# A change to a kernel

A Trainium2 kernel in raw Bass. Each change is traced through the code before it is run; then its result is given, and at the end why.

## The inputs

From the reference program:

~~~python
D_MODEL = 1024
BATCH = 1
SEQ = 512
DEPTH = 2
DEC_BATCH = 8
DEC_SEQ = 8
PAST_LEN = 256
PAGE_SIZE = 128
N_A = DEPTH // 2
N_B = DEPTH - N_A
CONV_W = 31
N_HEADS = 16
N_KV = 4
GROUP = N_HEADS // N_KV
HEAD_DIM = D_MODEL // N_HEADS
KV_W = N_KV * HEAD_DIM
Q_W = N_HEADS * HEAD_DIM
L_CMP = 32
STRIDE = 16
CMP_R = L_CMP // STRIDE
CMP_HID = 2 * HEAD_DIM
L_SEL = 64
TOP_N = 16
WINDOW = 512
Q_BLK = 128
D_FF = (8 * D_MODEL + 3 * 256 - 1) // (3 * 256) * 256
N_MOD = 6 * DEPTH + 4
EPS = 1e-6
FORCE = 1e3
NEG = -1e30
kernel_name = 'yoco_conformer_nsa_decoder_step'
~~~

The reference program's inputs, by name, type and shape:

~~~text
x_prompt: float32 [1, 512, 1024]
x_sample: float32 [8, 8, 1024]
cache_kv: float32 [20, 128, 4, 4, 64]
page_table: int32 [8, 2]
state_win: float32 [8, 256, 2, 4, 64]
state_conv: float32 [1, 8, 30, 1024]
c_prompt: float32 [1, 1024]
c_sample: float32 [8, 1024]
w_ada: float32 [1024, 16384]
b_ada: float32 [16384]
norm_g: float32 [2, 2, 1024]
conv_w_pw1: float32 [1, 1024, 2048]
conv_b_pw1: float32 [1, 2048]
conv_w_dw: float32 [1, 31, 1024]
conv_b_dw: float32 [1, 1024]
conv_ln_g: float32 [1, 1024]
conv_ln_b: float32 [1, 1024]
conv_w_pw2: float32 [1, 1024, 1024]
ffn_w_up: float32 [2, 1024, 5632]
ffn_w_down: float32 [2, 2816, 1024]
kv_norm_g: float32 [1024]
w_kv: float32 [1024, 1536]
w_cmp1: float32 [2, 32, 64, 128]
w_cmp2: float32 [2, 128, 64]
pe_cmp: float32 [2, 32, 64]
nsa_w_in: float32 [1, 1024, 1072]
nsa_w_o: float32 [1, 1024, 1024]
final_norm_g: float32 [1024]
~~~

## The kernel

This version passes the check below. Parts that the changes do not touch are left out, as marked.

~~~python
from contextlib import ExitStack
import concourse.bass as bass
from concourse import mybir
F32 = mybir.dt.float32
F32R = mybir.dt.float32r
I32 = mybir.dt.int32
ACT = mybir.ActivationFunctionType
ALU = mybir.AluOpType
AX = mybir.AxisListType
P = 128
D = 1024
DC = D // P
TP = 512
NB, NT = 8, 8
TS = NB * NT
T = TP + TS
HT = T // 2
CW = 31
# ... lines 19 to 21 left out
NH, NKV, G, HD = 16, 4, 4, 64
LC, ST = 32, 16
NCP = (TP - LC) // ST + 1
PAST = 256
NCS = (PAST + NT - LC) // ST + 1
PG = 128
NPG = PAST // PG
EPS = 1e-6
SCALE = HD ** -0.5
NKS = PAST + TS
FAR = 1e32
SLOPES = [2.0 ** (-8.0 * (h + 1) / NH) for h in range(NH)]
R_NG, R_B1, R_BDW, R_LNG, R_LNB, R_KVG, R_FING, R_PE, R_END = 0, 32, 48, 56, 64, 72, 80, 88, 120
NORMS = [(R_NG, 0, 1), (R_NG + 8, 3, 4), (R_KVG, 12, 13), (R_NG + 16, 6, 7), (R_NG + 24, 9, 10), (R_FING, 14, 15)]
STAT_OF = [0, 1, 2, 2, 3, 4]
GATES = [2, 5, 5, 8, 11, 11]
UNITS = []
for _j in range(DC):
    UNITS += [("pw1", 0, DC, _j * P, P), ("pw1", 0, DC, D + _j * P, P)]
# ... lines 41 to 46 stand in the diff
        for p in range(FHC):
            out += [(f"up{layer}", 0, DC, hf * FH + p * P, P), (f"up{layer}", 0, DC, FF + hf * FH + p * P, P)]
        out += [(f"down{layer}", hf * FH, FHC, m * P, P) for m in range(DC)]
    return out
# ... lines 51 to 55 left out
UNITS += [("in", 0, DC, _m * P, P) for _m in range(DC)] + [("in", 0, DC, D, 3 * NH)]
# ... lines 57 to 62 left out
STEPS = (CW + 3) // 4
RING = 3
LOOP_PAIRS = 3
LOOPS = FHC // LOOP_PAIRS
assert 2 * LOOP_PAIRS % RING == 0
STRIP = 512
N_STRIP = 16 * D // STRIP
# ... lines 70 to 77 stand in the diff
SMP_FRONT = [2, 6, 7, 9, 10, 11, 12, 13]
SMP_BACK = [3, 8, 8, 10, 12, 12, 14, 15]
def KVI(n):
    return PROMPTS[n]
# ... lines 82 to 140 left out
def build(nc, a, o, c):
    ctx = ExitStack()
    with ctx:
        sems = {}
        def S(name):
            if name not in sems:
                sems[name] = ctx.enter_context(nc.semaphore(name))
            return sems[name]
        base = [(nc.sbuf_base + 31) // 32 * 32]
        def at(name, shape, off, dt=F32):
            return nc.alloc_sbuf_tensor_at(name, shape, dt, offset=off)
        def place(name, shape, dt=F32):
# ... lines 153 to 166 left out
        sqb = at("sqb", [P, DC, T], rH)
# ... lines 168 to 173 left out
        u_s = at("u_s", [P, DC, CW - 1 + NT, NB], rF + DC * (CW - 1 + TP) * 4)
        y = at("y", [P, DC, T], rF + (DC * (CW - 1 + TP) + DC * NB * (CW - 1 + NT)) * 4)
        assert DC * (CW - 1 + TP) + DC * NB * (CW - 1 + NT) + DC * T <= 2 * FHC * T
        us4 = at("us4", [P, 4, (CW - 1 + NT) * NB], rF + (DC * (CW - 1 + TP) + DC * NB * (CW - 1 + NT) + DC * T) * 4)
        assert (DC * (CW - 1 + TP) + DC * NB * (CW - 1 + NT) + DC * T + 4 * NB * (CW - 1 + NT)) <= 2 * FHC * T
        rows0 = at("rows0", [P, 5, P], rF + DC * (CW - 1 + TP) * 4 + DC * NB * (CW - 1 + NT) * 4)
# ... lines 180 to 217 left out
        assert o3 + 1312 <= rA + RING_ADA * 4 * STRIP * 4
# ... lines 219 to 230 left out
        r = at("r", [P, T], rR2)
        oTs = at("oTs", [P, DC, TS], rR2)
        rMu = region(T * 4)
        mu = at("mu", [P, T], rMu)
# ... lines 235 to 240 stand in the diff
        stage = at("stage", [P, 2, D], rG)
        P2 = at("P2", [P, 8, 2 * NKV, TP // 16], rG)
        vc_s = at("vc_s", [NCS, NB, NKV, HD], rG)
        taps4 = at("taps4", [P, 2, 4, STEPS, 32], rG)
        ident = place("ident", [P, P])
        ones = place("ones", [P, P])
        vT = place("vT", [P, R_END])
        wdT = place("wdT", [P, CW * DC])
# ... lines 249 to 252 left out
        sel = place("sel", [P, 1 + NB])
        sel32 = place("sel32", [P, 32])
        wd4 = place("wd4", [P, 4, STEPS, DC])
        peb = place("peb", [P, 2])
        acoef = place("acoef", [P, DC, 1 + NB])
        epst = place("epst", [P, 1])
# ... lines 259 to 261 left out
        tmask = place("tmask", [P, NT])
# ... lines 263 to 270 left out
        assert base[0] <= nc.sbuf_usable_end, (base[0], nc.sbuf_usable_end)
        ps = ctx.enter_context(nc.psum_tensor("ps", [P, 8, 512], F32))
        def tile(u, w=P):
            s = 2 * (u % RING)
            return ps[0:w, s:s + 2, 0:HT]
# ... lines 276 to 282 stand in the diff
        stats0 = ps[:, 4:6, 0:HT]
        raw_in = [S(f"raw_in{i}") for i in range(RING)]
        hi_ready, lo_ready = S("hi_ready"), S("lo_ready")
        tile_done, tile_free = S("tile_done"), S("tile_free")
        ada_in = [S(f"ada_in{i}") for i in range(3)]
        ada_used, ada_row, ada_tr, ada_ev = S("ada_used"), S("ada_row"), S("ada_tr"), S("ada_ev")
# ... lines 289 to 294 left out
        def load_unit(sp, u, shift=0):
            name, r0, K, c0, w = UNITS[u]
            slot = u % RING
            src = W[name][r0:r0 + K * P, :].rearrange("(c p) n -> p c n", p=P)
            sp.dma_start(raw[:, slot, 0:K, 0:w], src[:, :, bass.ds(c0 + shift, w)]).then_inc(raw_in[slot], 16)
        def load_ada(sp, n):
            if n >= RING_ADA:
                sp.wait_ge(ada_used, n - RING_ADA + 1)
            c0, k0 = n // 2 * STRIP, n % 2 * 4
            sp.dma_start(ada[:, n % RING_ADA], wada[:, k0:k0 + 4, c0:c0 + STRIP]).then_inc(ada_in[n % RING_ADA], 16)
        SPLIT_AHEAD = 3
# ... lines 306 to 310 left out
        win_rows = a["state_win"].rearrange("b (q e) t h d -> b q e (t h d)", e=2)
# ... lines 312 to 314 left out
        wss = o["win_sample"].rearrange("b s t h d -> b s (t h d)")
        CMP_PLAN = {0: [], 1: [], 2: [("bias", 0), ("turn", 0), ("turn", 1)], 3: [("turn", 2), ("turn", 3)],
# ... lines 317 to 324 left out
                mine = [b for b in range(NB) if TURN[("s_oturn", b, 0)] % 2 == par]
                if mine:
                    turned(eng, ("s_oturn", mine[-1], 0))
        block = ctx.enter_context(nc.Block())
# ... lines 329 to 357 stand in the diff
                load_ada(sp, n_ada)
                n_ada += 1
            u_next = RING
            for u in range(U_PW2):
                sp.wait_ge(lo_ready, u_next - RING + 1)
                load_unit(sp, u_next)
                u_next += 1
                for _k in range(2 * STRIP_PLAN[u]):
# ... lines 366 to 371 stand in the diff
                    sp.wait_ge(lo_ready, u_next - RING + 1)
                    load_unit(sp, u_next)
                    u_next += 1
            for layer in range(2):
                if layer:
                    plain(U_WO)
                    for b in range(NB):
                        if b < 2:
                            sp.wait_ge(tile_done, U_WO)
                        elif b == 2:
                            sp.wait_ge(S("gs_dve"), 2)
                            sp.wait_ge(S("pt_pe"), TURN[("p_gates", 0, 0)] + 1)
                        else:
                            sp.wait_ge(S("s_pv"), b - 2)
                        for pg in range(NPG):
                            page = sp.value_load(pgt[0:1, b * NPG + pg:b * NPG + pg + 1], min_val=0,
                                                 max_val=a["cache_kv"].shape[0] - 1)
                            n = PG // 2
                            sp.dma_start(Cs[b % 3][pg * n:(pg + 1) * n],
                                         page_rows[bass.ds(page, 1), :, :, 512:1024].rearrange("n q e f -> (n q) e f"))\
                                .then_inc(S(f"s_in{b % 3}"), 16)
                        sp.dma_start(Cw[b % 3][:], win_rows[b]).then_inc(S(f"s_in{b % 3}"), 16)
                    sp.wait_ge(S("s_pv"), NB)
                    plain(U_WO + RING)
                for hf in range(2):
# ... lines 397 to 399 left out
                    with sp.Fori(0, LOOPS) as i:
                        for k in range(n):
                            sp.wait_ge(lo_ready, i * n + (u0 + k - RING + 1))
# ... lines 403 to 407 left out
        def _(pool):
            def load_rows(bk):
                if bk >= 5:
                    pool.wait_ge(S("xi_pe"), bk - 4)
# ... lines 412 to 415 left out
                else:
                    src = a["state_conv"].rearrange("l b t d -> (l b t) d")[120 * (bk - 5):120 * (bk - 4), :]
                pool.dma_start(rows_in(bk), src).then_inc(S(f"xi_in{ROW_BUF[bk]}"), 16)
            for bk in range(5):
                load_rows(bk)
            nc.gpsimd.memset(ones[:], 1.0).then_inc(S("const"), 1)
            nc.gpsimd.memset(epst[:], EPS).then_inc(S("const"), 1)
            nc.gpsimd.memset(cpad[:], 0.0).then_inc(S("const"), 1)
            nc.gpsimd.memset(u_p[:, :, 0:CW - 1], 0.0).then_inc(S("const"), 1)
            for bk in range(5, 7):
                load_rows(bk)
            pool.dma_start(pgt[:], a["page_table"].rearrange("b n -> (b n)").unsqueeze(0)).then_inc(S("pg_in"), 16)
            nc.gpsimd.memset(wd4[:], 0.0).then_inc(S("wd4"), 1)
            pool.wait_ge(S("xi_pe"), 7)
            pool.wait_ge(S("wd4"), 1)
            nc.gpsimd.memset(us4[96:P, :, (CW - 4 + NT) * NB:], 0.0).then_inc(S("wd4"), 1)
            pool.wait_ge(S("wd4"), 2)
            pool.wait_ge(S("vec_dve"), 4 + 16)
            for j in range(DC):
                if j >= 2:
# ... lines 436 to 453 stand in the diff
            pool.dma_start(distc[:], c["distc"]).then_inc(S("cb_in"), 16)
            pool.dma_start(maskc[:], c["maskc"]).then_inc(S("cb_in"), 16)
            pool.dma_start(tmask[:], c["tmask"]).then_inc(S("cb_in"), 16)
            pool.dma_start(tabc[:], c["tabc"]).then_inc(S("cb_in"), 16)
# ... lines 458 to 478 left out
            pool.wait_ge(S("st_ck"), sums_done(2))
            pool.dma_start(dist[:], c["dist"]).then_inc(S("dist_in"), 16)
            pool.wait_ge(S("hp_pe"), 3)
            pool.wait_ge(tile_free, U_KV + 10)
            for par in range(2):
                pool.dma_start(Ksw[64 * par:64 * par + 64], kvT[64 - 64 * par:128 - 64 * par, 0:4, 0:TP]).then_inc(S("ksw_in"), 16)
            for tb in range(5):
# ... lines 486 to 490 left out
                else:
                    pool.dma_start(kvs, stage[0:TS, 0, :]).then_inc(S("kv_out0"), 16)
                    pool.wait_ge(S("rt_ev"), 5 * tb + 5)
                    for b in range(NB):
                        pool.dma_start(wss[b, PAST:PAST + NT, :], winst[NT * b:NT * b + NT, 0, :]).then_inc(S("win_out"), 16)
# ... lines 496 to 522 left out
            pool.wait_ge(S("thru"), 32)
        @block.scalar
        def _(act):
            A = nc.scalar.activation
            def split_hi(u, ub=None):
# ... lines 528 to 537 left out
                    act.wait_ge(tile_done, i * n + (u - RING + 1))
                A(wh[:, u % RING, 0:K, 0:w], raw[:, u % RING, 0:K, 0:w], ACT.Copy).then_inc(hi_ready, 1)
            def strip_out(s_, turned):
                if s_ is not None:
# ... lines 542 to 548 stand in the diff
                        q = 4 * turned + k
                        A(mods[:, q, :], ps[:, 7, 16 * k:16 * k + 9], ACT.Identity, bias=badaT[:, q:q + 1]).then_inc(ada_ev, 1)
            def root(st):
                act.wait_ge(S("st_tb"), st)
                A(scrap[:], epst[:], ACT.Sqrt).then_inc(S("st_tb"), 1)
                act.wait_ge(S("st_ck"), sums_done(st))
                A(halves(r[:]), stats if st else stats0, ACT.Sqrt, scale=1.0 / D, bias=epst[:]).then_inc(S("st_rms"), 1)
            def square(st, m):
                act.wait_ge(x_upd, DC * {1: 0, 2: 2, 3: 3, 4: 5}[st] + m + 1)
                if m >= 2:
                    act.wait_ge(S("st_add"), 6 * (st - 1) + max(m - 2, 1))
                A(t2[:, m % 2, :], x[:, m, :], ACT.Square).then_inc(S("st_sq"), 1)
            def norm_hi(k):
                sh = NORMS[k][1]
                if k == 3:
                    act.wait_ge(tile_done, U_IN)
                if k < 5:
                    act.wait_ge(S("n_s"), 3 * k + 3)
                    A(Hh[:, :, TP:T], fs[:], ACT.Copy).then_inc(S("n_hi"), 1)
                for cc in range(DC):
                    act.wait_ge(S("n_t"), DC * k + cc + 1)
# ... lines 570 to 575 stand in the diff
            act.wait_ge(S("const"), 4)
            A(cpad[:, :, 0:1 + NB], ps[:, 6, 0:72].rearrange("p (b k) -> p k b", k=DC), ACT.Copy).then_inc(S("vec_act"), 1)
            def block_out(bk):
                act.wait_ge(S("xi_pe"), bk + 1)
                n = xi_rows[bk]
                src = ps[:, 2 * ROW_BANK[bk] + 1, 0:4 * n].rearrange("p (c t) -> p c t", c=4)
                if bk < 5:
                    dst = x[:, 4:8, bk * P:bk * P + n]
                else:
                    dst = u_s[:, 4:8, 0:CW - 1, 4 * (bk - 5):4 * (bk - 4)].rearrange("p c t b -> p c b t")
                    src = src.rearrange("p c (b t) -> p c b t", b=4)
                A(dst, src, ACT.Copy).then_inc(S("xi_act"), 1)
            def square0(c0, c1):
                for cc in range(c0, c1):
# ... lines 590 to 612 stand in the diff
                  ACT.Identity, bias=vT[:, R_BDW + j:R_BDW + j + 1]).then_inc(S("cs_ev"), 1)
            s_ = STRIPS_FIRST + 1
            for j in range(DC):
                for k in range(2):
                    u = 2 * j + k
                    if u == 1 or STRIP_PLAN[u] > 1:
                        strip_out(s_, s_ - 1)
                        s_ += 1
                    if k == 1:
                        act.wait_ge(tile_done, u + 1)
                        if j >= 2:
                            act.wait_ge(tile_free, 2 * (j - 1))
                        else:
                            act.wait_ge(S("n_lo"), 9)
                        A(halves(t2[:, j % 2, :]), tile(u), ACT.Sigmoid,
                          bias=vT[:, R_B1 + DC + j:R_B1 + DC + j + 1]).then_inc(S("sig"), 1)
                    split_hi(u + SPLIT_AHEAD)
                    if STRIP_PLAN[u]:
                        strip_out(s_, s_ - 1)
# ... lines 632 to 639 stand in the diff
            A(stage[0:TS, 1, :].rearrange("p (b f) -> p b f", b=2), ps[0:TS, 2:4, :], ACT.Copy).then_inc(S("cr_ev"), 1)
            act.wait_ge(S("cr_ev"), 2)
            act.dma_start(o["conv_prompt"][0, 0], stage[0:CW - 1, 0, :]).then_inc(S("cr_out"), 16)
# ... lines 643 to 660 stand in the diff
            def ffn(layer):
                act.wait_ge(S("n_lo"), 9 * (2 if layer == 0 else 5))
                for hf in range(2):
                    u0 = U_FFN[layer] + hf * F_UNITS
                    q0 = (2 * layer + hf) * FHC
                    for p in range(FHC):
# ... lines 667 to 669 left out
                        split_hi(ua + SPLIT_AHEAD)
                        if q >= 2:
                            act.wait_ge(S("ff_lo"), q - 1)
                        A(halves(t), tile(ua), ACT.Silu).then_inc(S("ff_silu"), 1)
                        split_hi(ua + 1 + SPLIT_AHEAD)
                        act.wait_ge(tile_free, ua + 2)
                        A(ah[:, p, :], t, ACT.Copy).then_inc(S("ff_hi"), 1)
                    for m in range(DC):
                        split_hi(u0 + 2 * FHC + m + SPLIT_AHEAD)
# ... lines 679 to 685 left out
            def cmp_turn(b):
# ... lines 687 to 689 left out
                A(CPv[:, :, b % 4].rearrange("p f h n -> p h n f"),
                  ps[:, 7, :].rearrange("p (h n f) -> p h n f", h=NKV, f=8), ACT.Copy).then_inc(S("cp_act"), 1)
            def cmp_hidden(g2):
                n = 4 * NKV * NCS
                for t in range(2):
# ... lines 695 to 698 left out
                    A(dst, ps[:, 6 + t, 0:n], ACT.Silu, bias=peb[:, t:t + 1]).then_inc(S("hc"), 1)
            def cmp_bias():
                act.wait_ge(S("hp_pe"), 1)
                A(peb[:], ps[:, 6, 0:2], ACT.Copy).then_inc(S("hc"), 1)
                act.wait_ge(S("hc"), 1)
            def cmp_prompt():
                for t in range(2):
                    act.wait_ge(S("hp_pe"), 2 + t)
                    A(t2[:, 0, P * t:P * t + G * NCP], ps[:, 6 + t, 0:G * NCP], ACT.Silu, bias=peb[:, t:t + 1]).then_inc(S("hc"), 1)
# ... lines 708 to 720 left out
            def rows_out(k):
# ... lines 722 to 727 left out
                if g3 == 0 and tb == 0:
                    act.wait_ge(S("cr_out"), 16 * (1 + NT))
                dst = stage[0:n, tb % 2, 512 * g3:512 * g3 + 512] if g3 < 2 else winst[0:n, tb % 2, :]
                A(dst, src, ACT.Copy).then_inc(S("rt_ev"), 1)
                if g3:
                    A(vrow[0:n, tb, g3 - 1].rearrange("p h d -> p (h d)"), src[:, 256:512], ACT.Copy).then_inc(S("rt_ev"), 1)
# ... lines 734 to 754 left out
            def evacuate(m):
# ... lines 756 to 759 left out
                if what == "turn":
                    if freed(m):
                        act.wait_ge(S("pv"), freed(m))
                    K = NCP if x_ == 0 else P
# ... lines 764 to 823 left out
            for tb in range(5):
# ... lines 825 to 828 left out
                A(stage[0:n, tb % 2, 512:1024], ps[0:n, 2 * (tb % 3) + 1, :], ACT.Copy).then_inc(S("fe_act"), 1)
        @block.vector
        def _(dve):
            V = nc.vector
            def split_lo(u):
                if u >= NU:
                    return
                K, w = UNITS[u][2], UNITS[u][4]
                dve.wait_ge(hi_ready, u + 1)
                V.tensor_tensor(wl[:, u % RING, 0:K, 0:w], raw[:, u % RING, 0:K, 0:w],
                                wh[:, u % RING, 0:K, 0:w].bitcast(F32), ALU.subtract).then_inc(lo_ready, 1)
            def norm(k):
                g0, sh, sc = NORMS[k]
# ... lines 842 to 846 left out
                dve.wait_ge(ada_ev, 2 * max(4 * (sh + 1), 4 * (sc + 1)))
                V.scalar_tensor_tensor(acoef[:], mods[:, sc * DC:(sc + 1) * DC, :], 1.0,
                                       vT[:, g0:g0 + DC].unsqueeze(2).to_broadcast([P, DC, 1 + NB]),
                                       ALU.add, ALU.mult).then_inc(S("n_a"), 1)
# ... lines 851 to 865 left out
                V.tensor_tensor(f4, f4, per_seq(mods[:, sh * DC:(sh + 1) * DC, 1:]), ALU.add).then_inc(S("n_s"), 1)
# ... lines 867 to 871 left out
                def low(cc):
                    dve.wait_ge(S("n_hi"), 9 * k + cc + 2)
                    V.scalar_tensor_tensor(Hl[:, cc, 0:TP], t2[:, cc % 2, 0:TP], mods[:, sh * DC + cc, 0:1],
                                           Hh[:, cc, 0:TP].bitcast(F32), ALU.add, ALU.subtract).then_inc(S("n_lo"), 1)
# ... lines 876 to 885 left out
            def add_square(st, m):
                if m in (0, DC - 1):
                    return
                dve.wait_ge(S("st_sq"), DC * st + m + 1)
                if m > 1:
                    dve.wait_ge(S("st_add"), 6 * (st - 1) + m - 1)
                V.tensor_tensor(mu[:], t2[:, 0, :] if m == 1 else mu[:], t2[:, m % 2, :], ALU.add).then_inc(S("st_add"), 1)
            def residual(rs, m, u):
# ... lines 894 to 897 left out
                V.tensor_tensor(rtmp[:, m % 2, :].rearrange("p (b t) -> p b t", b=NB),
                                t[:, 1, HT - TS:HT].rearrange("p (b t) -> p b t", b=NB),
                                mods[:, g, 1:].unsqueeze(2).to_broadcast([P, NB, NT]), ALU.mult).then_inc(S("r_s"), 1)
                V.scalar_tensor_tensor(x[:, m, 0:HT], t[:, 0, :], mods[:, g, 0:1], x[:, m, 0:HT],
                                       ALU.mult, ALU.add).then_inc(S("r_p"), 1)
                V.scalar_tensor_tensor(x[:, m, HT:TP], t[:, 1, 0:TP - HT], mods[:, g, 0:1], x[:, m, HT:TP],
                                       ALU.mult, ALU.add).then_inc(tile_free, 1)
                dve.wait_ge(S("r_s"), DC * rs + m + 1)
# ... lines 906 to 918 stand in the diff
                    for g in range(4):
# ... lines 920 to 925 stand in the diff
                if bk < 5:
                    dst = x[:, 0:4, bk * P:bk * P + n]
                else:
                    dst = u_s[:, 0:4, 0:CW - 1, 4 * (bk - 5):4 * (bk - 4)].rearrange("p c t b -> p c b t")
# ... lines 930 to 935 left out
            dve.wait_ge(S("const"), 4)
            taps = S("conv")
            odd_sum = r[:, 0:TP]
            for j in range(DC):
                ua = 2 * j
                split_lo(ua + SPLIT_AHEAD)
# ... lines 942 to 944 left out
                V.scalar_tensor_tensor(u_p[:, j, n0:n0 + HT], ta[:, 0, :], b1, sg[:, 0:HT], ALU.add, ALU.mult).then_inc(S("glu_p"), 1)
                V.scalar_tensor_tensor(u_p[:, j, n0 + HT:n0 + TP], ta[:, 1, 0:TP - HT], b1, sg[:, HT:TP],
                                       ALU.add, ALU.mult).then_inc(S("glu_p"), 1)
                V.scalar_tensor_tensor(u_s[:, j, n0:, :].rearrange("p t b -> p b t"), ta[:, 1, TP - HT:HT].rearrange("p (b t) -> p b t", b=NB), b1,
                                       sg[:, TP:T].rearrange("p (b t) -> p b t", b=NB), ALU.add, ALU.mult).then_inc(tile_free, 2)
# ... lines 950 to 953 left out
                V.tensor_scalar(acc[0], u_p[:, j, 0:TP], wj[0], vT[:, R_BDW + j:R_BDW + j + 1],
                                ALU.mult, ALU.add).then_inc(taps, 1)
# ... lines 956 to 961 left out
                V.scalar_tensor_tensor(acc[0], u_p[:, j, 2:2 + TP], wj[2], acc[0], ALU.mult, ALU.add).then_inc(taps, 1)
                per = 4
                with dve.Fori(0, (CW - 3) // per) as i:
                    for k in range(3, 3 + per):
                        dve.wait_ge(taps, i * per + (n0 + k - 1))
                        V.scalar_tensor_tensor(acc[k % 2], u_p[:, j, bass.ds(i * per + k, TP)],
                                               wdT[:, bass.ds(i * (per * DC) + (k * DC + j), 1)], acc[k % 2],
                                               ALU.mult, ALU.add).then_inc(taps, 1)
                dve.wait_ge(taps, n0 + CW)
                V.tensor_tensor(acc[0], acc[0], acc[1], ALU.add).then_inc(taps, 1)
            dve.wait_ge(S("ln_mu"), 1)
            dve.wait_ge(S("cs_ev"), DC)
            dve.wait_ge(taps, (CW + 1) * DC)
            for cc in range(DC):
                V.tensor_tensor(y[:, cc, :], y[:, cc, :], mu[:], ALU.subtract).then_inc(S("ln_yc"), 1)
            dve.wait_ge(S("ln_rms"), 1)
# ... lines 978 to 985 left out
            ln_t(1)
            for cc in range(DC):
                if cc + 2 < DC:
# ... lines 989 to 994 stand in the diff
                add_square(1, m)
            def ffn(layer):
                for hf in range(2):
                    u0 = U_FFN[layer] + hf * F_UNITS
                    q0 = (2 * layer + hf) * FHC
                    for p in range(FHC):
                        q = q0 + p
                        split_lo(u0 + 2 * p + SPLIT_AHEAD)
                        dve.wait_ge(tile_done, u0 + 2 * p + 2)
                        dve.wait_ge(S("ff_silu"), q + 1)
                        t = halves(t2[:, q % 2, :])
                        V.tensor_tensor(t, tile(u0 + 2 * p + 1), t, ALU.mult).then_inc(tile_free, 2)
                        split_lo(u0 + 2 * p + 1 + SPLIT_AHEAD)
# ... lines 1008 to 1033 left out
            def cmp_pairs():
                dve.wait_ge(S("cr_out"), 16 * (1 + NT))
# ... lines 1036 to 1047 left out
            for f in range(12):
                u = U_KV + f
                dve.wait_ge(tile_done, u + 1)
                V.tensor_copy(halves(kvT[:, KV_SLOT[f], :]), tile(u)).then_inc(tile_free, 1)
                split_lo(u + SPLIT_AHEAD)
                if f == 9:
                    dve.wait_ge(tile_free, U_KV + 4)
# ... lines 1055 to 1063 left out
            dve.wait_ge(tile_free, U_IN)
            norm(3)
            for t in range(DC):
# ... lines 1067 to 1069 left out
                for par in range(2):
                    V.tensor_scalar(qs[64 * (kv % 2):64 * (kv % 2) + 64, kv // 2, :, 2 * (t % 2) + par, :],
                                    smp_cols(tile(u)[64 * par:64 * par + 64]), -SCALE, None,
                                    ALU.mult).then_inc(S("q_dve") if par == 0 else tile_free, 1)
# ... lines 1074 to 1080 left out
            def scores(n, a):
# ... lines 1082 to 1088 left out
                for par in range(2):
                    g = 2 * (a // 2) + par
                    s = 2 * g + a % 2
                    V.tensor_tensor_reduce(out=Pp[:, n % 2, s, 0:L], in0=ps[:, 2 * (k % 2) + par, 0:L], in1=dist[:, TP - L:TP],
                                           scale=SLOPES[G * kv + g], scalar=3.0e38, op0=ALU.add, op1=ALU.min,
# ... lines 1094 to 1125 left out
            def s_scores(b):
                k = SLOT[("s_score", b, 0)]
                bank, nm = 2 * (k % 2), nminS[:, b % 2, :]
# ... lines 1129 to 1134 left out
                V.tensor_tensor_reduce(out=Ps[:, b % 2, 0, :], in0=ps[:, bank, 0:NKS], in1=tabs[:, b, :],
                                       scale=1.0, scalar=3.0e38, op0=ALU.add, op1=ALU.min,
                                       accum_out=nm[:, 1:2]).then_inc(S("s_z"), 1)
                V.tensor_tensor(z, ps[:, bank, NKS:NKS + NCS], tabc[:], ALU.add).then_inc(S("s_z"), 1)
                V.tensor_tensor_reduce(out=Ps[:, b % 2, 1, :], in0=ps[:, bank + 1, 0:NKS], in1=tabs[:, b, :],
                                       scale=1.0, scalar=3.0e38, op0=ALU.add, op1=ALU.min,
# ... lines 1141 to 1153 left out
            def evacuate(m):
# ... lines 1155 to 1158 left out
                if what == "turn":
                    if freed(m):
                        dve.wait_ge(S("pv"), freed(m))
                    K = NCP if x_ == 0 else P
# ... lines 1163 to 1238 left out
        def _(pe):
            M = nc.tensor.matmul
            def tr(out, in_):
                return nc.tensor.transpose(out, in_, ident[0:in_.shape[0], 0:in_.shape[0]])
            def dense(u, hi, lo, ready=None, tiles=1, midway=None):
                K, w = UNITS[u][2], UNITS[u][4]
                pe.wait_ge(lo_ready, u + tiles)
                if u + tiles > RING:
                    pe.wait_ge(tile_free, u + tiles - RING)
# ... lines 1248 to 1260 left out
            def strip(s_):
                for hf in range(2):
                    n = 2 * s_ + hf
                    pe.wait_ge(ada_in[n % RING_ADA], 16 * (n // RING_ADA + 1))
                    if hf == 0 and s_:
                        pe.wait_ge(ada_row, s_)
                    for g in range(4):
                        last = M(ps[32 * g:32 * g + 32, 6, :], cpad[:, 4 * hf + g, :], ada[:, n % RING_ADA, g, :],
                                 start=(hf == 0), stop=(hf == 1))
                    last.then_inc(ada_used, 1)
            convs = 0
            def turn_strip(s_):
                pe.wait_ge(ada_row, s_ + 1)
                if convs:
                    pe.wait_ge(S("cs_ev"), convs)
# ... lines 1276 to 1282 stand in the diff
                    last = M(ps[:, bank + h, 0:HT], ones[:], src[:, h * HT:(h + 1) * HT], start=(cc == 0), stop=(cc == n - 1))
                last.then_inc(done, 1)
            def stat(st):
                pe.wait_ge(S("st_add"), 6 * st)
                sum_chunk(mu, 0, S("st_ck"), 2)
                pe.wait_ge(S("st_sq"), DC * (st + 1))
                sum_chunk(t2[:, (DC - 1) % 2, :], 1, S("st_ck"), 2)
# ... lines 1290 to 1295 left out
            tr(ps[:, 6, 0:72], rows0[0:72, 4, :]).then_inc(S("c_pe"), 1)
            def block_in(bk):
                n = xi_rows[bk]
                pe.wait_ge(S(f"xi_in{ROW_BUF[bk]}"), 16 * (1 + bk // 5))
                if ROW_BANK[bk] in ROW_BANK[:bk]:
                    before = max(k for k in range(bk) if ROW_BANK[k] == ROW_BANK[bk])
                    pe.wait_ge(S("xi_dve"), before + 1)
                    pe.wait_ge(S("xi_act"), before + 1)
                for cc in range(DC):
# ... lines 1305 to 1338 stand in the diff
            pe.wait_ge(S("xi_act"), 7)
            s_ = STRIPS_FIRST + 1
            def next_strip():
                nonlocal s_
                strip(s_)
                turn_strip(s_ - 1)
# ... lines 1345 to 1351 stand in the diff
                                 us4[:, g, 4 * i * NB:(4 * i + NT) * NB], start=(i == 0), stop=(i == STEPS - 1))
                last.then_inc(S("cs_pe"), 1)
            dense(0, Hh, Hl, normed(0), tiles=RING, midway=next_strip)
            for u in range(U_PW2):
                if u >= RING:
                    dense(u, Hh, Hl, midway=next_strip if STRIP_PLAN[u] > 1 else None)
                if STRIP_PLAN[u]:
                    next_strip()
                if u in CONV_AT:
# ... lines 1361 to 1372 stand in the diff
            for cc in range(DC):
# ... lines 1374 to 1387 stand in the diff
            def updated(u0, K, hi, lo, st, ready, tiles):
                dense(u0, hi, lo, ready, tiles=tiles)
                for m in range(DC):
                    if m >= tiles:
                        dense(u0 + m, hi, lo)
                if st is not None:
                    stat(st)
            updated(U_PW2, DC, Hh, Hl, 1, ln_ready, RING)
# ... lines 1396 to 1439 left out
            def cmp_keys(g2):
                n = 4 * NKV * NCS
                pe.wait_ge(S("hc"), 2 + 2 * g2)
                M(ps[0:HD, 6, 0:n], w2t[:, 0, :], t2[:, 1, 0:n], start=True, stop=True).then_inc(S("kc_pe"), 1)
# ... lines 1444 to 1453 left out
            def cmp_prompt_out():
                pe.wait_ge(S("hc"), 7)
                M(ps[0:HD, 6, 0:G * NCP], w2t[:, 0, :], t2[:, 0, 0:G * NCP], start=True, stop=True).then_inc(S("kc_pe"), 1)
# ... lines 1457 to 1520 left out
            def turn(m):
# ... lines 1522 to 1527 left out
                bank = free_turn(m)
                K = P if br < 2 else NCP
# ... lines 1530 to 1533 left out
            def product(n, x_):
# ... lines 1535 to 1542 left out
                K = P if br < 2 else NCP
# ... lines 1544 to 1548 left out
            def s_keys(m):
                _w, b, br = m
                bank = free_turn(m)
# ... lines 1552 to 1558 left out
            def s_scores(b):
                k = SLOT[("s_score", b, 0)]
                bank = 2 * (k % 2)
# ... lines 1562 to 1580 left out
            def s_turn(m):
# ... lines 1582 to 1585 left out
                bank = free_turn(m)
                for kb in range(3):
                    K = P if kb < 2 else TS
# ... lines 1589 to 1612 left out
            def s_out_turn(m):
                b = m[1]
                pe.wait_ge(S("o_free"), ORD[("sample", b)] + 1)
                bank = free_turn(m)
# ... lines 1617 to 1621 left out
            for m in ATT:
# ... lines 1623 to 1641 left out
                elif what == "s_gates":
                    bank = free_turn(m)
# ... lines 1644 to 1648 left out
                elif what == "p_gates":
                    bank = free_turn(m)
# ... lines 1651 to 1653 left out
                elif what == "vc":
                    bank = free_turn(m)
# ... lines 1656 to 1687 left out
def shape_constants():
# ... lines 1689 to 1710 left out
    sel = np.zeros((P, 1 + NB))
# ... lines 1712 to 1729 left out
    for name, shape in _OUTS:
# ... lines 1731 to 1734 left out
~~~

## The check

Each version is built for the chip and then run in the instruction-level simulator with its race detector on. The run must end, and the outputs must be finite and agree with the reference within bounds. A version can fail by a data race, a semaphore race, a deadlock, NaN or inf, wrong values, a read of memory that it has not written, or a refusal by the build. The simulator fills memory that was never written with NaN and refuses most reads of bytes that still belong to an earlier tile.

## Change 1, to the kernel above

~~~diff
--- before.py
+++ after.py
@@ -41,6 +41,7 @@
 U_PW2 = len(UNITS)
 UNITS += [("pw2", 0, DC, _m * P, P) for _m in range(DC)]
 CONV_AT = {2 * j + 5: j for j in range(DC - 2)}
+ROWS_AT = {2 * j + 3: j for j in range(DC - 1)}
 def _ffn_units(layer):
     out = []
     for hf in range(2):
@@ -70,8 +71,10 @@
 STRIPS_FIRST = 4
 ROW_BUF = [0, 1, 2, 3, 4, 0, 1]
 ROW_BANK = [0, 1, 2, 0, 1, 0, 1]
-STRIP_PLAN = [0, 0, 1] + [2] * 12 + [1]
-assert len(STRIP_PLAN) == U_PW2 and sum(STRIP_PLAN) + 2 == N_STRIP - STRIPS_FIRST
+STRIP_PLAN = [0, 0, 1] + [1, 1, 2, 1] * 3 + [1]
+STRIPS_TAIL, STRIPS_LN = 6, 3
+assert len(STRIP_PLAN) == U_PW2
+assert STRIPS_FIRST + 2 + sum(STRIP_PLAN) + STRIPS_TAIL + STRIPS_LN == N_STRIP
 RING_ADA = 3
 PROMPTS = [(0, 1), (0, 3), (1, 3), (1, 1), (2, 1), (0, 2), (2, 3), (0, 0),
            (3, 3), (1, 0), (1, 2), (2, 0), (2, 2), (3, 1), (3, 2), (3, 0)]
@@ -235,6 +238,7 @@
         dist = at("dist", [P, TP], rMu)
         adarow = at("adarow", [P, STRIP], rMu)
         rS = region(DC * TS * 4)
+        ada_rows = (adarow, at("adarow2", [P, STRIP], rS))
         fs = at("fs", [P, DC, TS], rS)
         qs = at("qs", [P, 2, NB, G, NT], rS)
         rG = region(2 * D * 4)
@@ -276,7 +280,9 @@
         def halves(ap):
             return ap.rearrange("p (b t) -> p b t", b=2)
         def sums_done(st):
-            return DC + 2 * st
+            return 1 + 2 * st
+        def row_of(s_):
+            return ada_rows[s_ >= STRIPS_FIRST + 2]
         def smp_cols(t_):
             return t_[:, 1, HT - TS:HT].rearrange("p (b t) -> p b t", b=NB)
         stats = ps[:, 6:8, 0:HT]
@@ -329,29 +335,11 @@
         @block.sync
         def _(sp):
             sp.dma_start(ident[:], c["ident"]).then_inc(S("id_in"), 16)
-            sp.dma_start(rows0[0:8, 4, :], a["c_prompt"].rearrange("b (k p) -> (b k) p", p=P)).then_inc(S("c_in"), 16)
-            sp.dma_start(rows0[8:72, 4, :], a["c_sample"].rearrange("b (k p) -> (b k) p", p=P)).then_inc(S("c_in"), 16)
             sp.dma_start(sel[:], c["sel"]).then_inc(S("id_in"), 16)
             n_ada = 0
             while n_ada < RING_ADA:
                 load_ada(sp, n_ada)
                 n_ada += 1
-            vrows = rows0[0:R_END, 0, :]
-            at_row = 0
-            for name, n in (("norm_g", 32), ("conv_b_pw1", 16), ("conv_b_dw", 8), ("conv_ln_g", 8),
-                            ("conv_ln_b", 8), ("kv_norm_g", 8), ("final_norm_g", 8), ("pe_cmp", 32)):
-                flat = a[name]
-                dims = "abcd"[:len(flat.shape)]
-                if len(dims) > 1:
-                    flat = flat.rearrange(f"{' '.join(dims)} -> ({' '.join(dims)})")
-                sp.dma_start(vrows[at_row:at_row + n, :], flat.rearrange("(r p) -> r p", p=P)).then_inc(S("vec_in"), 16)
-                at_row += n
-            wd = a["conv_w_dw"].rearrange("a w (c p) -> (a w c) p", p=P)
-            for i in range(2):
-                sp.dma_start(rows0[0:124, 1 + i, :], wd[124 * i:124 * i + 124, :]).then_inc(S("vec_in"), 16)
-            sp.dma_start(rows0[:, 3, :], a["b_ada"].rearrange("(r p) -> r p", p=P)).then_inc(S("vec_in"), 16)
-            load_ada(sp, n_ada)
-            n_ada += 1
             for u in range(RING):
                 load_unit(sp, u)
             while n_ada < 2 * (STRIPS_FIRST + 2) + RING_ADA:
@@ -366,6 +354,9 @@
                     if n_ada < 2 * N_STRIP:
                         load_ada(sp, n_ada)
                         n_ada += 1
+            while n_ada < 2 * N_STRIP:
+                load_ada(sp, n_ada)
+                n_ada += 1
             def plain(to):
                 nonlocal u_next
                 while u_next < to:
@@ -436,18 +427,11 @@
                     pool.wait_ge(S("cs_pe"), j - 1)
                 nc.gpsimd.tensor_tensor(taps4[:, j % 2], sel32[:].unsqueeze(1).unsqueeze(1).to_broadcast([P, 4, STEPS, 32]),
                                         wd4[:, :, :, j:j + 1].to_broadcast([P, 4, STEPS, 32]), ALU.mult).then_inc(S("taps_in"), 1)
-                pool.wait_ge(tile_free, 2 * (j + 1))
-                if j:
-                    pool.wait_ge(S("cs_pe"), j)
-                for g in range(4):
-                    for sh in range(4):
-                        n = (CW - 1 + NT - sh) * NB
-                        pool.dma_start(us4[32 * sh:32 * sh + 32, g, 0:n],
-                                       u_s[32 * g:32 * g + 32, j, sh:, :].rearrange("p t b -> p (t b)")).then_inc(S("us4_in"), 16)
-            pool.wait_ge(ada_used, 2 * N_STRIP)
-            pool.dma_start(o["conv_sample"][0, :, 0:CW - 1 - NT, :],
-                           a["state_conv"][0, :, NT:CW - 1, :]).then_inc(S("thru"), 16)
-            pool.dma_start(wss[:, 0:PAST, :], a["state_win"].rearrange("b s t h d -> b s (t h d)")).then_inc(S("thru"), 16)
+                if j == 0:
+                    pool.wait_ge(ada_used, 2 * STRIPS_FIRST + 4)
+                    pool.dma_start(o["conv_sample"][0, :, 0:CW - 1 - NT, :],
+                                   a["state_conv"][0, :, NT:CW - 1, :]).then_inc(S("thru"), 16)
+                    pool.dma_start(wss[:, 0:PAST, :], a["state_win"].rearrange("b s t h d -> b s (t h d)")).then_inc(S("thru"), 16)
             pool.wait_ge(tile_done, U_PW2 + 1)
             pool.wait_ge(ada_ev, 16 * DC)
             pool.dma_start(w2t[:], a["w_cmp2"].rearrange("t e d -> e t d")).then_inc(S("cb_in"), 16)
@@ -542,7 +526,7 @@
                     act.wait_ge(ada_used, 2 * s_ + 2)
                     if s_:
                         act.wait_ge(ada_tr, s_)
-                    A(adarow[:], ps[:, 6, :], ACT.Copy).then_inc(ada_row, 1)
+                    A(row_of(s_)[:], ps[:, 6, :], ACT.Copy).then_inc(ada_row, 1)
                 if turned is not None:
                     act.wait_ge(ada_tr, turned + 1)
                     for k in range(4):
@@ -570,6 +554,22 @@
                     dst = Hh if k < 5 else xf
                     A(dst[:, cc, 0:TP], t2[:, cc % 2, 0:TP], ACT.Identity,
                       bias=mods[:, sh * DC + cc, 0:1]).then_inc(S("n_hi"), 1)
+            act.dma_start(rows0[0:8, 4, :], a["c_prompt"].rearrange("b (k p) -> (b k) p", p=P)).then_inc(S("c_in"), 16)
+            act.dma_start(rows0[8:72, 4, :], a["c_sample"].rearrange("b (k p) -> (b k) p", p=P)).then_inc(S("c_in"), 16)
+            vrows = rows0[0:R_END, 0, :]
+            at_row = 0
+            for name, n in (("norm_g", 32), ("conv_b_pw1", 16), ("conv_b_dw", 8), ("conv_ln_g", 8),
+                            ("conv_ln_b", 8), ("kv_norm_g", 8), ("final_norm_g", 8), ("pe_cmp", 32)):
+                flat = a[name]
+                dims = "abcd"[:len(flat.shape)]
+                if len(dims) > 1:
+                    flat = flat.rearrange(f"{' '.join(dims)} -> ({' '.join(dims)})")
+                act.dma_start(vrows[at_row:at_row + n, :], flat.rearrange("(r p) -> r p", p=P)).then_inc(S("vec_in"), 16)
+                at_row += n
+            wd = a["conv_w_dw"].rearrange("a w (c p) -> (a w c) p", p=P)
+            for i in range(2):
+                act.dma_start(rows0[0:124, 1 + i, :], wd[124 * i:124 * i + 124, :]).then_inc(S("vec_in"), 16)
+            act.dma_start(rows0[:, 3, :], a["b_ada"].rearrange("(r p) -> r p", p=P)).then_inc(S("vec_in"), 16)
             act.wait_ge(S("c_in"), 32)
             A(rows0[0:72, 4, :], rows0[0:72, 4, :], ACT.Silu).then_inc(S("c_silu"), 1)
             act.wait_ge(S("c_pe"), 1)
@@ -590,23 +590,33 @@
                     A(sqb[:, cc, :], x[:, cc, :], ACT.Square).then_inc(S("st_sq"), 1)
             for bk in range(5):
                 block_out(bk)
-            strip_out(0, None)
             act.wait_ge(S("xi_dve"), 5)
             act.wait_ge(S("xi_act"), 5)
+            square0(0, DC)
+            strip_out(0, None)
+            block_out(5)
             act.wait_ge(S("vec_dve"), 3)
-            square0(0, 3)
             strip_out(1, 0)
-            square0(3, 8)
             for u in range(SPLIT_AHEAD):
                 split_hi(u)
-            strip_out(2, 1)
-            block_out(5)
             block_out(6)
             root(0)
+            strip_out(2, 1)
             strip_out(3, 2)
             strip_out(None, STRIPS_FIRST - 1)
+            norm_hi(0)
             strip_out(STRIPS_FIRST, None)
-            norm_hi(0)
+            def sample_rows(j):
+                if j == 0:
+                    act.wait_ge(S("wd4"), 2)
+                act.wait_ge(tile_free, 2 * (j + 1))
+                if j:
+                    act.wait_ge(S("cs_pe"), j)
+                for g in range(4):
+                    for sh in range(4):
+                        n = (CW - 1 + NT - sh) * NB
+                        A(us4[32 * sh:32 * sh + 32, g, 0:n], u_s[32 * g:32 * g + 32, j, sh:, :].rearrange("p t b -> p (t b)"),
+                          ACT.Copy).then_inc(S("us4_in"), 1)
             def sample_out(j):
                 act.wait_ge(S("cs_pe"), j + 1)
                 A(y[:, j, TP:T].rearrange("p (b t) -> p t b", b=NB), ps[:, 7, TS:2 * TS].rearrange("p (t b) -> p t b", b=NB),
@@ -632,8 +642,14 @@
                         s_ += 1
                     if u in CONV_AT:
                         sample_out(CONV_AT[u])
-            strip_out(None, N_STRIP - 1)
-            sample_out(DC - 2)
+                    if u in ROWS_AT:
+                        sample_rows(ROWS_AT[u])
+            for k in range(STRIPS_TAIL):
+                strip_out(s_, s_ - 1)
+                s_ += 1
+                if k == 1:
+                    sample_out(DC - 2)
+            sample_rows(DC - 1)
             sample_out(DC - 1)
             act.wait_ge(S("cr_pe"), 1)
             A(stage[0:CW - 1, 0, :].rearrange("p (b f) -> p b f", b=2), ps[0:CW - 1, 0:2, :], ACT.Copy).then_inc(S("cr_ev"), 1)
@@ -643,18 +659,26 @@
             for t in range(NT):
                 act.dma_start(o["conv_sample"][0, :, CW - 1 - NT + t, :], stage[NB * t:NB * t + NB, 1, :]).then_inc(S("cr_out"), 16)
             act.wait_ge(S("ln_pe"), DC)
-            A(halves(mu[:]), stats, ACT.Copy, scale=1.0 / D).then_inc(S("ln_mu"), 1)
+            A(halves(mu[:]), stats0, ACT.Copy, scale=1.0 / D).then_inc(S("ln_mu"), 1)
             for cc in range(DC):
                 act.wait_ge(S("ln_yc"), cc + 1)
                 A(sqb[:, cc, :], y[:, cc, :], ACT.Square).then_inc(S("ln_sq"), 1)
+                if cc == 1:
+                    strip_out(s_, s_ - 1)
+                    s_ += 1
             act.wait_ge(S("ln_pe"), 2 * DC)
-            A(halves(r[:]), stats, ACT.Sqrt, scale=1.0 / D, bias=epst[:]).then_inc(S("ln_rms"), 1)
+            A(halves(r[:]), stats0, ACT.Sqrt, scale=1.0 / D, bias=epst[:]).then_inc(S("ln_rms"), 1)
+            while s_ < N_STRIP:
+                strip_out(s_, s_ - 1)
+                s_ += 1
             for cc in range(DC):
                 act.wait_ge(S("ln_t"), cc + 1)
                 A(y[:, cc, :], t2[:, cc % 2, :], ACT.Silu, scale=vT[:, R_LNG + cc:R_LNG + cc + 1],
                   bias=vT[:, R_LNB + cc:R_LNB + cc + 1]).then_inc(S("ln_s"), 1)
                 act.wait_ge(S("ln_s"), cc + 1)
                 A(Hh[:, cc, :], y[:, cc, :], ACT.Copy).then_inc(S("ln_hi"), 1)
+                if cc == 1:
+                    strip_out(None, N_STRIP - 1)
             for m in range(DC):
                 split_hi(U_PW2 + m + SPLIT_AHEAD)
                 square(1, m)
@@ -906,13 +930,17 @@
                 V.tensor_tensor(x[:, m, TP:T], x[:, m, TP:T], rtmp[:, m % 2, :], ALU.add).then_inc(x_upd, 1)
             for bk in range(7):
                 if bk == 5:
+                    dve.wait_ge(S("st_sq"), 1)
+                    for cc in range(1, DC):
+                        dve.wait_ge(S("st_sq"), cc + 1)
+                        if cc > 1:
+                            dve.wait_ge(S("st_a0"), cc - 1)
+                        V.tensor_tensor(sqb[:, 0, :], sqb[:, 0, :], sqb[:, cc, :], ALU.add).then_inc(S("st_a0"), 1)
                     dve.wait_ge(S("vec_pe"), 1)
                     V.tensor_copy(vT[:], ps[:, 7, 0:R_END]).then_inc(S("vec_dve"), 1)
                     V.tensor_copy(wdT[:], ps[:, 7, R_END:R_END + 248]).then_inc(S("vec_dve"), 1)
                     V.tensor_copy(badaT[:], ps[:, 7, 384:512]).then_inc(S("vec_dve"), 1)
                     V.tensor_reduce(sel32[:], ident[:].rearrange("p (g c) -> p c g", c=32), AX.X, ALU.add).then_inc(S("vec_dve"), 1)
-                    for u in range(SPLIT_AHEAD):
-                        split_lo(u)
                     dve.wait_ge(S("wd4"), 1)
                     dve.wait_ge(S("vec_dve"), 2)
                     wd_k = wdT[:].rearrange("p (k c) -> p k c", c=DC)
@@ -920,6 +948,9 @@
                         for sh in range(4):
                             V.tensor_copy(wd4[32 * sh:32 * sh + 32, g, 0:(CW - sh + 3) // 4, :],
                                           wd_k[32 * g:32 * g + 32, sh:CW:4, :]).then_inc(S("vec_dve"), 1)
+                if bk == 6:
+                    for u in range(SPLIT_AHEAD):
+                        split_lo(u)
                 dve.wait_ge(S("xi_pe"), bk + 1)
                 n = xi_rows[bk]
                 src = ps[:, 2 * ROW_BANK[bk], 0:4 * n].rearrange("p (c t) -> p c t", c=4)
@@ -989,6 +1020,7 @@
                     ln_t(cc + 2)
                 dve.wait_ge(S("ln_hi"), cc + 1)
                 V.tensor_tensor(Hl[:, cc, :], y[:, cc, :], Hh[:, cc, :].bitcast(F32), ALU.subtract).then_inc(S("ln_lo"), 1)
+            dve.wait_ge(ada_ev, 4 * N_STRIP)
             for m in range(DC):
                 residual(0, m, U_PW2 + m)
                 split_lo(U_PW2 + m + SPLIT_AHEAD)
@@ -1276,7 +1308,7 @@
                 if s_:
                     pe.wait_ge(ada_ev, 4 * s_)
                 for k in range(4):
-                    last = M(ps[:, 7, 16 * k:16 * k + 9], adarow[:, P * k:P * k + P], sel[:], start=True, stop=True)
+                    last = M(ps[:, 7, 16 * k:16 * k + 9], row_of(s_)[:, P * k:P * k + P], sel[:], start=True, stop=True)
                 last.then_inc(ada_tr, 1)
             def sum_chunk(src, cc, done, n=DC, bank=6):
                 for h in range(2):
@@ -1305,34 +1337,29 @@
                     last = tr(ps[:, 2 * ROW_BANK[bk] + cc // 4, (cc % 4) * n:(cc % 4 + 1) * n],
                               rows_in(bk)[:, cc * P:(cc + 1) * P])
                 last.then_inc(S("xi_pe"), 1)
-            def sums0(c0, c1):
-                for cc in range(c0, c1):
-                    pe.wait_ge(S("st_sq"), cc + 1)
-                    sum_chunk(sqb[:, cc, :], cc, S("st_ck"), bank=4)
             for bk in range(5):
                 block_in(bk)
-            pe.wait_ge(S("const"), 4)
-            pe.wait_ge(S("vec_act"), 1)
-            strip(0)
             pe.wait_ge(S("vec_in"), 16 * 11)
             tr(ps[:, 7, 0:R_END], rows0[0:R_END, 0, :])
             tr(ps[:, 7, R_END:R_END + 124], rows0[0:124, 1, :])
             tr(ps[:, 7, R_END + 124:R_END + 248], rows0[0:124, 2, :])
             tr(ps[:, 7, 384:512], rows0[:, 3, :]).then_inc(S("vec_pe"), 1)
+            pe.wait_ge(S("const"), 4)
+            pe.wait_ge(S("vec_act"), 1)
+            strip(0)
+            block_in(5)
             pe.wait_ge(S("vec_dve"), 3)
+            strip(1)
+            turn_strip(0)
             pe.wait_ge(S("xi_dve"), 3)
             pe.wait_ge(S("xi_act"), 3)
-            strip(1)
-            turn_strip(0)
-            sums0(0, 3)
-            strip(2)
-            turn_strip(1)
-            sums0(3, 8)
-            block_in(5)
+            pe.wait_ge(S("st_a0"), DC - 1)
+            sum_chunk(sqb[:, 0, :], 0, S("st_ck"), 1, bank=4)
             block_in(6)
-            strip(3)
-            turn_strip(2)
-            turn_strip(3)
+            for s_ in range(2, STRIPS_FIRST):
+                strip(s_)
+                turn_strip(s_ - 1)
+            turn_strip(STRIPS_FIRST - 1)
             strip(STRIPS_FIRST)
             pe.wait_ge(S("st_rms"), 1)
             pe.wait_ge(S("xi_dve"), 7)
@@ -1345,7 +1372,7 @@
                 s_ += 1
             def sample_conv(j):
                 pe.wait_ge(S("taps_in"), j + 1)
-                pe.wait_ge(S("us4_in"), 16 * 16 * (j + 1))
+                pe.wait_ge(S("us4_in"), 16 * (j + 1))
                 for i in range(STEPS):
                     for g in range(4):
                         last = M(ps[32 * g:32 * g + 32, 7, TS:2 * TS], taps4[:, j % 2, g, i, :],
@@ -1361,12 +1388,12 @@
                     pe.wait_ge(ada_ev, 4 * (s_ - 1))
                     sample_conv(CONV_AT[u])
                     convs += 1
-            turn_strip(N_STRIP - 1)
-            pe.wait_ge(ada_ev, 4 * N_STRIP)
-            for j in range(DC - 2, DC):
-                if j == DC - 1:
-                    pe.wait_ge(S("cs_ev"), DC - 1)
-                sample_conv(j)
+            for k in range(STRIPS_TAIL):
+                next_strip()
+                if k == 1:
+                    pe.wait_ge(ada_ev, 4 * (s_ - 1))
+                    sample_conv(DC - 2)
+                    convs += 1
             pe.wait_ge(tile_free, U_PW2)
             for cc in range(DC):
                 tr(ps[0:CW - 1, cc // 4, (cc % 4) * P:(cc % 4 + 1) * P], u_p[:, cc, TP:TP + CW - 1])
@@ -1374,14 +1401,21 @@
                 last = tr(ps[0:TS, 2 + cc // 4, (cc % 4) * P:(cc % 4 + 1) * P],
                           u_s[:, cc, CW - 1:, :].rearrange("p t b -> p (t b)"))
             last.then_inc(S("cr_pe"), 1)
+            pe.wait_ge(ada_ev, 4 * (s_ - 1))
+            sample_conv(DC - 1)
+            convs += 1
             pe.wait_ge(S("cs_ev"), DC)
             for cc in range(DC):
                 pe.wait_ge(S("conv"), (CW + 1) * (cc + 1))
-                sum_chunk(y[:, cc, :], cc, S("ln_pe"))
+                sum_chunk(y[:, cc, :], cc, S("ln_pe"), bank=4)
+            next_strip()
             pe.wait_ge(S("ln_mu"), 1)
             for cc in range(DC):
                 pe.wait_ge(S("ln_sq"), cc + 1)
-                sum_chunk(sqb[:, cc, :], cc, S("ln_pe"))
+                sum_chunk(sqb[:, cc, :], cc, S("ln_pe"), bank=4)
+            while s_ < N_STRIP:
+                next_strip()
+            turn_strip(N_STRIP - 1)
             def ln_ready(cc):
                 pe.wait_ge(S("ln_lo"), cc + 1)
             pe.wait_ge(S("cr_ev"), 2)
~~~

### Trace

1. The hunks in order:
- `ROWS_AT` is a new map.
- `STRIP_PLAN` is thinned, with `STRIPS_TAIL` and `STRIPS_LN` added.
- `adarow2` is placed on `rS`, which `fs` and `qs` also use.
- `sums_done` becomes 1+2·st, and `row_of` is new.
- SP loses its `rows0` loads and one `load_ada`, and gains a closing ada loop.
- Pool loses the `us4` DMAs, and its two `thru` DMAs move to j=0.
- ACT takes the `rows0` DMAs, a new front order, `sample_rows`, and strips in the tail and LN. LN reads `stats0` (banks 4-5).
- DVE pre-adds `sqb` (`st_a0`), issues the first `split_lo` calls later, and waits for `ada_ev` 128 before the residual.
- PE is reordered to match. `us4_in` counts 16 per j.

2. Strip counts. The plan is 3+12+1 = 16 entries with sum 1+15+1 = 17, and 4+2+17+6+3 = 32 = `N_STRIP`. PE does strips 0..4, strip 5 in `midway` of unit 0, strips 6..22 by plan, 23..28 in the tail, 29 between the LN sums, and 30 and 31 after them. ACT does 0..4, 5 at u=1, 17 by plan, six in the tail, one at cc=1, and two after the rms. The sequences match, and both end with turn 31.

3. SP order. It loads n up to 14, then 34 more in the 16 trips, giving 49, and then 49..63. Could those last loads block units that PE needs? The trips have already loaded units 3..18. n=63 waits for `ada_used` 61, the first half of strip 30, which PE issues before any pw2 unit and which needs only `ada_row` 30 (ACT at cc=1). Within trip u, the unit load precedes that trip's ada loads, so `split_hi(u+3)` is fed. No cycle appears.

4. Front order.
- PE does `block_in` 0..4, the vector transposes into bank 7, `strip(0)` into bank 6 after `vec_act`, and `block_in(5)`. It then waits for `vec_dve` 3.
- ACT copies blocks 0..4, squares eight chunks, copies strip 0 and block 5, and only then waits for `vec_dve` 3.
- DVE reaches the vector copies after `st_sq` 8 and `vec_pe`, both already supplied.
- PE `strip(1)` waits for `ada_row` 1 and `turn_strip(0)` follows. ACT `strip_out(1,0)` waits for `ada_tr` 1.
- ACT then does `split_hi`, and DVE's `split_lo` at bk=6 follows it.
- `block_in(6)` needs `st_a0` 7 and the row buffers, not bk 6 on DVE. No loop forms.

5. First statistic. DVE adds `sqb[:, cc, :]` into chunk 0. Each add waits for `st_sq` cc+1 and, for cc>1, for `st_a0` cc-1, so the dependent adds are separated by a semaphore. PE waits for `st_a0` 7 and sums once with n=1, so start and stop are both set and `st_ck` becomes 1 = `sums_done(0)`. Each later `stat` adds two, giving 3 and 5. Banks 4-5 held block 2, and `xi_dve` 3 and `xi_act` 3 are waited on first. Unit 2 then uses those banks after `st_rms` 1.

6. Does moving `strip_out(STRIPS_FIRST, None)` behind `norm_hi(0)` deadlock? Strip 5 in dense(0)'s midway waits for `ada_row` 5, hence for norm_hi(0). That depends on DVE `n_s`, `n_t` and the shared `t2` pair. The printed lines give it no wait on unit 0's result. `norm(0)` needs `ada_ev` 16, given by `strip_out(None, 3)` beforehand. It runs through.

7. `adarow2`. STRIP·4 = 2048 bytes and DC·TS·4 = 2048 bytes, so it fits. Could strip 6 overwrite `fs` while DVE still forms the sample low part? The first write is at ACT u=2. At u=1 ACT has waited for `n_lo` 9, the last of norm 0. Each next copy waits for `ada_tr` s, so PE has read the previous row. The next `fs` write, in a later norm, follows DVE's `ada_ev` 128. `mu` on `rMu` is written in LN, when only strips up to 5 have used `adarow` and `ada_tr` is far past them.

8. `sample_rows`. j=0 at u=3 waits for `wd4` 2 and `tile_free` 2, and writes sixteen pieces. PE at u=5 waits for 16 = 16·1. j=6 runs at u=15 after `sample_out(5)` and waits for `cs_pe` 6, and j=7 after the tail waits for `cs_pe` 7. For sh=3, n = 35·8 = 280, where Pool's memset starts; reads reach (28+8)·8 = 288. sh=2 covers 288. All bytes read are written. `u_s` history written by ACT is older than the `sig` that DVE needed before `tile_free`. Shapes are 32 partitions by n, with starts at multiples of 32. The Trainium skill's SBUF page says ScalarE reads and writes SBUF, so operand and memory are legal.

9. Could `sample_rows` stall the strips? At u=5, j=1 waits for `tile_free` 4, which needs units 2 and 3 and `sig` 2, all earlier. At u=15, j=6 waits for `tile_free` 14, likewise earlier.

10. Bank 7. The PSUM page of the Trainium skill makes two engines in one bank and quadrant a collision, even at disjoint columns. Before each conv PE waits for `ada_ev` 4·(s_-1). For conv 6 s_=25 gives 96, supplied by `strip_out(24,23)`. For conv 7 s_=29 gives 112, supplied by `strip_out(28,27)`. Each turn waits for `cs_ev` convs, so turn 24 follows `sample_out(6)`. Conv 7 therefore also follows that read. Turn 28 comes after `cs_ev` 8.

11. `cr_pe` now fires before conv 7, while `stage` shares `rG` with `taps4`. Could ACT overwrite taps being read? ACT writes `stage` only after `sample_out(7)`, which waits for `cs_pe` 8. That closes it.

12. LN on banks 4-5. The first sums follow `tile_free` 16; the second follow `ln_mu`. Unit 17 reuses the banks and waits for `ln_lo`, which follows `ln_rms` through `ln_t`. Bank 6 is then free for strips 29..31. `strip(29)` needs `ada_row` 29 from the tail. ACT at cc=1 waits for `ada_used` 60 and `ada_tr` 29, both issued before PE's `ln_mu` wait. Strips 30 and 31 alternate in the same way. `strip_out(None, 31)` at cc=1 needs turn 31, which PE issues before `ln_ready`. `stat(1)` in banks 6-7 follows ACT squares issued after that read.

13. Pool. Removing the `ada_used` 64 wait leaves `ada_ev` 128 before the loads over the ada region, which implies all strips are read. The early `thru` DMAs write DRAM rows disjoint from the later ones. `vec_in` is still 8+2+1 = 11 DMAs.

14. No fault follows from the printed lines. The riskiest access is the `adarow2` write over `fs`, closed by `act.wait_ge(S("n_lo"), 9)`. Next is the reuse of bank 7, closed by the `ada_ev` and `cs_ev` waits. The left-out middle of `dense` and the region list leave some doubt. The forecast is that it passes.

Verdict before the run: it passes the check (chance of passing: 82 in 100).

### Result

The version passed the check.

## Why change 1 passed

A near version failed with a data race:

~~~text
RaceCondition: Single-core race (core 0)
WRITE(stage_114) without proper synchronization with prior op WRITE(taps4_117) which is Pool instruction #29, but this WRITE is only synchronized with Pool instructions through #28.
Prior Instruction I-1018 :  PL TensorTensor wait:S[cs_pe]>=6 out=[dt.float32@taps4_117_set+1024:[[2048, 128], [1, 1024]]] in=[dt.float32@sel32_126_set:[[32, 128], [0, 4], [0, 8], [1, 32]], dt.float32@wd4_127_set+7:[[256, 128], [8, 32], [0, 32]]] op=AluOpType.mult  update:S[taps_in]++1
[cut]
~~~

From that version to this one:

~~~diff
--- before.py
+++ after.py
@@ -651,4 +651,5 @@
                     sample_out(DC - 2)
             sample_rows(DC - 1)
+            sample_out(DC - 1)
             act.wait_ge(S("cr_pe"), 1)
             A(stage[0:CW - 1, 0, :].rearrange("p (b f) -> p b f", b=2), ps[0:CW - 1, 0:2, :], ACT.Copy).then_inc(S("cr_ev"), 1)
@@ -658,5 +659,4 @@
             for t in range(NT):
                 act.dma_start(o["conv_sample"][0, :, CW - 1 - NT + t, :], stage[NB * t:NB * t + NB, 1, :]).then_inc(S("cr_out"), 16)
-            sample_out(DC - 1)
             act.wait_ge(S("ln_pe"), DC)
             A(halves(mu[:]), stats0, ACT.Copy, scale=1.0 / D).then_inc(S("ln_mu"), 1)
~~~

`stage` and `taps4` share `rG`, so an ACT copy into `stage` must follow the tap products on Pool that wrote the same bytes.

The message names that product. Its wait is `cs_pe` 6, which `pool.wait_ge(S("cs_pe"), j - 1)` gives at j = 7. Its output starts at +1024, which is slot 1, bytes 4096 to 8191. `stage[:, 1, :]` covers the same bytes, so the racing write is likely the copy into `stage[0:TS, 1, :]`; the message is cut before it names it.

In both versions PE issues the `cr_pe` transposes before `sample_conv(DC - 1)`. `cr_pe` therefore does not imply that conv 7, or the taps it waited for, is done. In the near version `sample_out(DC - 1)` stood after the `stage` writes, so ACT was ordered with Pool only through #28.

Here it stands before them: `act.wait_ge(S("cs_pe"), j + 1)` is 8, conv 7 has waited for `taps_in` 8, and #29 is covered.

In the kernel before the change, PE ran both last convs before the transposes, so `cr_pe` alone sufficed. The rule, that a write over shared bytes needs a semaphore path from another engine's earlier access, comes from the message and the code.

On a chip. No chip run of this version is shown, and a pass in the simulator leaves that open.

The trace in hindsight. The forecast was right. Step 11 decided it: `sample_out(7)` waits for `cs_pe` 8. It asked about taps "being read"; the message names Pool's write, which the same wait covers through `taps_in` 8.

Step 3 is false in "needs only `ada_row` 30": `strip(30)` also waits for `ada_in`, and PE first passes `ln_mu` and `ln_sq` 8. Step 4's "needs `st_a0` 7 and the row buffers" leaves out `xi_dve` 5 and `xi_act` 5 for `block_in(6)`.

Step 6 rests on the left-out body of `norm`; step 8's `sig` argument rests on left-out lines before the GLU. The pass settles, for the simulator, the doubts about `dense` and the region list.

To carry over. When work is reordered so that a semaphore fires before the last use of a shared region, check that every later write there still waits on a signal given by that use or by something ordered after it, covering the other engine's writes as well as its reads.
